# A change to a kernel

A Trainium2 kernel in raw Bass. Each change is traced through the code before it is run; then its result is given, and at the end why.

## The inputs

From the reference program:

~~~python
D_MODEL = 1024
BATCH = 1
SEQ = 256
DEPTH = 2
D_MIX = D_MODEL
D_CONV = D_MIX // 4
D_LRU = D_MIX // 4
D_ATTN = D_MIX // 2
CONV_KERNEL = 31
LRU_HEADS = 4
LRU_HEAD_DIM = D_LRU // LRU_HEADS
LRU_CONV = 4
LRU_C = 8.0
HEAD_DIM = 64
N_Q_HEADS = D_ATTN // HEAD_DIM
N_KV_HEADS = 2
GQA_REP = N_Q_HEADS // N_KV_HEADS
KV_DIM = N_KV_HEADS * HEAD_DIM
WINDOW = 128
BLOCK = 128
REL_BUCKETS = 32
REL_MAX_DIST = 128
D_FF = 2816
ALPHA = (2.0 * DEPTH) ** 0.25
BETA = (8.0 * DEPTH) ** -0.25
LN_EPS = 1e-5
D_IN = 2 * D_CONV + 2 * D_LRU + D_ATTN + 2 * KV_DIM
DEPTH_2 = 1
GRID_W = 64
CTX_LEN = 256
ATT_HEADS = 8
ATT_KV_HEADS = 2
ATT_GROUPS = ATT_HEADS // ATT_KV_HEADS
ATT_DIM = ATT_HEADS * HEAD_DIM
KV_DIM_2 = ATT_KV_HEADS * HEAD_DIM
ROPE_BASE = 10000.0
ATT_SCALE = HEAD_DIM ** -0.5
NEG_INF = -1e30
RWKV_HEADS = 8
RWKV_DIM = RWKV_HEADS * HEAD_DIM
DECAY_LORA = 64
ICL_LORA = 64
GATE_LORA = 128
GN_EPS = 64e-5
N_EXPERTS = 32
TOP_K = 4
D_EXPERT = D_MODEL
SWIGLU_LIMIT = 7.0
def setup_inputs(seed=0):
    out = dict(first_inputs(seed))
    for name, value in second_inputs(seed + 1).items():
        if name != "x":
            out[name + "_2"] = value
    return out
def setup_inputs(seed=0):
    import zlib
    import numpy as np
    out = dict(_drawn_inputs(seed))
    spreads = {}
    factors = {'conv_dw_b': 3.121,
     'conv_ln_b': 4.797,
     'lru_ba': 6.479,
     'lru_bx': 8.0,
     'attn_sinks': 8.0,
     'g_post_ffn_2': 4.015,
     'att_sinks_2': 8.0,
     'w2_f_2': 3.088,
     'ln_x_b_2': 3.653,
     'b_router_2': 2.857,
     'b_gate_up_2': 8.0,
     'b_down_2': 8.0}
    for name, (base, spread) in spreads.items():
        noise = np.random.default_rng([zlib.crc32(name.encode()), seed]).standard_normal(out[name].shape)
        drawn = base * np.exp(spread * noise) if base else spread * noise
        out[name] = jnp.asarray(drawn.astype(out[name].dtype))
    for name, factor in factors.items():
        out[name] = (out[name] * factor).astype(out[name].dtype)
    return out
~~~

## The kernel

This version passes the check below. Parts that the changes do not touch are left out, as marked.

~~~python
from contextlib import ExitStack
import math
import numpy as np
import concourse.bass as bass
from concourse import mybir
F32 = mybir.dt.float32
BF16 = mybir.dt.bfloat16
I32 = mybir.dt.int32
ALU = mybir.AluOpType
ACT = mybir.ActivationFunctionType
AX = mybir.AxisListType
P = 128
T = 256
D = 1024
KD = D // P
LAYERS = 2
F = 2816
FCH = F // 256
TAPS, LTAPS = 31, 4
HEADS = 8
BLK = 2048
RING = 6
ALPHA = (2.0 * LAYERS) ** 0.25
LN_EPS = 1e-5
# ... lines 25 to 27 left out
EXPERTS = 32
CAP = 64
PASSES = T // CAP
EXTRA = 16
CH = 64
# ... lines 33 to 38 stand in the diff
ADA_PART = 6
LAYER_BLOCKS = 2 * FFN_BLOCKS + IN_BLOCKS + OUT_BLOCKS
TURN_BLOCKS = LAYER_BLOCKS + 2 * ADA_PART
# ... lines 42 to 44 left out
ADA0 = LAYERS * LAYER_BLOCKS
PROJ0 = ADA0 + ADA_BLOCKS
# ... lines 47 to 49 left out
BLOCKS = MOE0 + EXPERTS * EXPERT_BLOCKS
# ... lines 51 to 74 left out
def constants():
# ... lines 76 to 113 left out
    slot = np.arange(P) % 64
# ... lines 115 to 118 left out
        both = np.concatenate([strict, incl], 1) * 1.0
# ... lines 120 to 130 left out
def bass_two_blocks(nc, weights, vectors, consts, x_t, ctx_t, moe_bias, out, stop=99):
    ctx = ExitStack()
    with ctx:
        def sb(name, shape, dt=F32):
            return ctx.enter_context(nc.sbuf_tensor(name, shape, dt))
        def sem(name):
            return ctx.enter_context(nc.semaphore(name))
        ps = ctx.enter_context(nc.psum_tensor("ps", [P, 8, 512], F32))
# ... lines 139 to 141 left out
        X = sb("X", [P, KD, T])
        EPS2 = sb("EPS2", [P, 4])
        arena = sb("arena", [P, 30868])
        rel_scratch = nc.dram_tensor("rel_scratch", [HEADS, P, 384], F32, kind="Internal").ap()
        def V(name, i=0, n=None):
            at, m = VEC[name]
            return vec[:, at + i:at + i + (1 if n is None else n)]
        def C(name):
            at, m = CON[name]
            return con[:, at:at + m]
        ident = C("ident")
        def area(start, *shape):
            n = int(np.prod(shape))
            a = arena[:, start:start + n]
            if len(shape) == 1:
                return a, start + n
            names = "abcd"[:len(shape)]
# ... lines 159 to 165 stand in the diff
        U, o = area(o, 14, T)
        YP, o = area(o, 2, TAPS - 1 + T)
# ... lines 168 to 174 left out
        YC, o = area(o, KD, T)
# ... lines 176 to 181 left out
        DN, o = area(o, HEADS, 2)
        LC, o = area(o, 2 * LAYERS)
# ... lines 184 to 196 stand in the diff
        ZR, _ = area(8192, 15, NSEQ, T + 2)
        G, _ = area(15932, 16, T)
# ... lines 199 to 262 left out
        turns = EXPERTS + EXTRA + 1
# ... lines 264 to 295 left out
        T3a, _ = area(22016, 3 * D // 2)
# ... lines 297 to 299 left out
        XT, _ = area(26260, 2, D)
        GR, _ = area(28308, D)
        GB, _ = area(29332, KD, P)
# ... lines 303 to 312 stand in the diff
        score_shifted, exp_ready, prob_ready = sem("score_shifted"), sem("exp_ready"), sem("prob_ready")
        pt_ready, pt_copied = sem("pt_ready"), sem("pt_copied")
        attn_ready, attn_copied = sem("attn_ready"), sem("attn_copied")
        lru_in, lru_gates, lru_acts, lru_m2 = sem("lru_in"), sem("lru_gates"), sem("lru_acts"), sem("lru_m2")
        lru_mult, lru_done = sem("lru_mult"), sem("lru_done")
        conv_ready, cmean_ready, cc_ready, csq_ready = (sem(n) for n in ("conv_ready", "cmean_ready", "cc_ready", "csq_ready"))
        cvar_ready, cstd_ready, cnorm_ready, conv_done = (sem(n) for n in ("cvar_ready", "cstd_ready", "cnorm_ready", "conv_done"))
# ... lines 320 to 356 left out
        LB = [l * TURN_BLOCKS for l in range(LAYERS)]
# ... lines 358 to 368 left out
        def _(sp):
            sp.dma_start(X[:, :, :], x_t).then_inc(x_loaded, 16)
            sp.dma_start(vec[:, :], vectors).then_inc(vec_loaded, 16)
            sp.dma_start(con[:, :], consts).then_inc(con_loaded, 16)
# ... lines 373 to 377 left out
            for b in range(RING, ordered * RING):
                sp.wait_ge(block_used, b - RING + 1)
                sp.dma_start(ring[:, b % RING, :], weights[stored(b), :, :]).then_inc(slot_loaded[b % RING], 16)
            with sp.Fori(ordered, rounds) as r:
                for s in range(RING):
                    sp.wait_ge(block_used, r * RING + (s - RING + 1))
                    sp.dma_start(ring[:, s, :], weights[r * RING + s, :, :]).then_inc(slot_loaded[s], 16)
            for b in range(rounds * RING, nblk):
                sp.wait_ge(block_used, b - RING + 1)
# ... lines 387 to 389 left out
            with sp.If(extra > 0):
                with sp.Fori(0, extra) as t:
                    who = sp.value_load(WHO[0:1, bass.ds(t, 1)], min_val=0, max_val=EXPERTS - 1)
                    for j in range(EXPERT_BLOCKS):
                        b = BLOCKS + j
                        sp.wait_ge(block_used, t * EXPERT_BLOCKS + (b - RING + 1))
# ... lines 396 to 398 left out
        def _(pool):
            pool.wait_ge(rv_ready, 1)
            pool.dma_start(rel_scratch, RV[0:HEADS, :].unsqueeze(1).broadcast_to([HEADS, P, 384])).then_inc(rv_stored, 16)
            pool.wait_ge(rv_stored, 16)
            for h in range(HEADS):
                band = bass.AP(rel_scratch.tensor, h * P * 384 + 127, [[383, P], [1, 256]])
# ... lines 405 to 411 stand in the diff
            nc.gpsimd.memset(TR[:, :, :], 1.0).then_inc(tri_one, 1)
            pool.wait_ge(tri_one, 1)
            nc.gpsimd.affine_select(out=TR[:, :, :], in_=TR[:, :, :], compare_op=ALU.is_gt, fill=0.0, base=0,
# ... lines 415 to 418 left out
        def _(pe):
            mm = nc.tensor.matmul
            def loaded(b):
                if isinstance(b, int):
# ... lines 423 to 430 stand in the diff
                        if which == 0 and J is not None:
                            pe.wait_ge(hidden_ready, J)
                        w = ring[:, s, :].rearrange("p (k n) -> p k n", k=KD)
# ... lines 434 to 474 stand in the diff
                    pe.wait_ge(act_step, ACT_STEP["silc_ready"])
                for some, place in ((range(4), 0), (range(4, 6), 2 * (q % 2))):
                    for i in some:
                        loaded(base + i)
                    for k in range(KD):
                        for i in some:
                            g = i % 4 + place
                            last = mm(ps[32 * g:32 * g + 32, bank, (i // 4) * T:(i // 4 + 1) * T], SILP[:, k, 0:32], W(base + i, KD)[:, k, :],
                                      start=(k == 0), stop=(k == KD - 1))
                            if k == KD - 1:
                                last.then_inc(block_used, 1)
            def mixer(l):
                base = LB[l] + FFN_BLOCKS
                for b in range(IN_BLOCKS):
                    loaded(base + b)
                    if b >= 4:
                        pe.wait_ge(u_copied, l * IN_BLOCKS + b - 3)
                    w = W(base + b, KD)
# ... lines 493 to 498 stand in the diff
                pe.wait_ge(u_copied, (l + 1) * IN_BLOCKS)
                for n in range(2):
                    last = nc.tensor.transpose(ps[:, 4, n * P:(n + 1) * P], U[:, 13, n * P:(n + 1) * P], ident)
                last.then_inc(vt_ready, 1)
                pe.wait_ge(lru_in, l + 1)
                for which in range(2):
# ... lines 505 to 508 left out
                for h in range(HEADS):
                    g, t = divmod(h, 4)
                    if h >= 4:
                        pe.wait_ge(score_read, l * HEADS + h - 3)
# ... lines 513 to 520 left out
                for t in range(2):
                    last = mm(ps[:, 4, 0:T], C("ones_c"), CV[:, t, :], start=(t == 0), stop=(t == 1))
                last.then_inc(cmean_ready, 1)
                pe.wait_ge(csq_ready, l + 1)
# ... lines 525 to 530 stand in the diff
                for q in range(6):
                    if q == 3:
# ... lines 533 to 535 left out
                    for i in range(4):
                        n = 4 * q + i
                        last = nc.tensor.transpose(ps[:, 4 + (q + 1) % 4, i * P:(i + 1) * P], SC[:, n // 3, n % 3, :], ident)
                    last.then_inc(pt_ready, 1)
                pe.wait_ge(pt_copied, (l + 1) * 6)
# ... lines 541 to 547 stand in the diff
                ada_rows(2 * l + 1, 6)
                if l == LAYERS - 1:
                    pe.wait_ge(ada_copied, 2 * LAYERS)
                    turned = ps[:, 7, 0:96].rearrange("p (q i f s) -> p q i f s", q=4, i=6, f=2)
                    picks = ident.rearrange("p (a b e) -> p a b e", a=2, b=2)[:, :, :, 0:2]
                    for f in range(2):
                        for q in range(2 * LAYERS):
                            mm(turned[:, q, 0:4, f, :], ADR[:, q * T + f * P:q * T + (f + 1) * P], picks.rearrange("p a b e -> p (a b) e"),
                               start=True, stop=True)
                        for h in range(2):
# ... lines 558 to 575 stand in the diff
                return slice(hp * 64, hp * 64 + 64)
            def second():
                pe.wait_ge(act_step, ACT_STEP["h_sq"])
                for k in range(KD):
                    last = mm(ps[:, 7, :], C("ones_d"), HSQ[:, k, :, :].rearrange("p s t -> p (s t)"), start=(k == 0), stop=(k == KD - 1))
                last.then_inc(pe_step, 1)
                pe.wait_ge(dve_step, DVE_STEP["h_ready"])
                for b in range(PROJ_BLOCKS):
                    loaded(PROJ0 + b)
                    w = W(PROJ0 + b, KD)
                    for f in range(2):
# ... lines 587 to 591 left out
                        dst = ps[:, c % 8, :].rearrange("p (s t) -> p s t", s=2)
# ... lines 593 to 600 left out
                    if 2 * b + 1 < ZT:
                        last.then_inc(block_used, 1)
                    else:
                        pe.wait_ge(tile_done, PROJ_BLOCKS)
                        pe.sem_inc(block_used, 1)
# ... lines 606 to 652 left out
                for d in range(2):
# ... lines 654 to 662 left out
                    for m in range(4):
# ... lines 664 to 709 left out
                        for x, c in enumerate(pair):
# ... lines 711 to 728 left out
                            for p in range(4):
                                for hp in range(2):
                                    dst = ps[two(hp), 7, p * CH:(p + 1) * CH]
                                    mm(dst, BK[two(hp), 0, p, :], UU[two(hp), p, :], start=True, stop=False)
                                    last = mm(dst, BK[two(hp), 1, p, :], VM[two(hp), c, p, :], start=False, stop=True)
                            if i >= 4:
                                for p in range(4):
                                    for hp in range(2):
                                        dst = ps[two(hp), 6, p * CH:(p + 1) * CH]
# ... lines 738 to 785 left out
            def moe():
# ... lines 787 to 827 left out
                def expert(E):
                    def products(bank, stationary, chooser, column, first):
# ... lines 830 to 832 left out
                        for k in range(KD):
                            for half in range(2):
# ... lines 835 to 839 left out
                                if k % 4 == 3:
                                    last.then_inc(block_used, 1)
# ... lines 842 to 869 left out
                    combine(EXPERTS)
# ... lines 871 to 877 stand in the diff
            for l in range(LAYERS):
                ffn(2 * l, LB[l])
                ln(3 * l)
                mixer(l)
                ln(3 * l + 1)
                ffn(2 * l + 1, LB[l] + FFN_BLOCKS + IN_BLOCKS + 2 * ADA_PART + OUT_BLOCKS)
                ln(3 * l + 2)
# ... lines 885 to 887 left out
        def _(act):
            A = nc.scalar.activation
            def ffn(n, base):
                def silu(used, buf, prev):
                    act.wait_ge(block_used, used)
                    if prev is not None:
                        act.wait_ge(hidden_ready, prev + 1)
                    A(SG[:, buf, :, :].rearrange("p f t -> p (f t)"), ps[:, 4 + buf, :], ACT.Silu).then_inc(silu_ready, 1)
                J0 = n * FCH
                silu(base + 1, J0 % 2, J0 - 1 if n else None)
# ... lines 898 to 908 stand in the diff
                half = slice(64 * (q % 2), 64 * (q % 2) + 64)
                at = 4 * T + (q // 2) * T
                A(ADR[half, at:at + T], ps[half, bank, T:2 * T], ACT.Copy).then_inc(ada_copied, 1)
            def mixer(l):
                for b in range(IN_BLOCKS):
                    act.wait_ge(block_used, LB[l] + FFN_BLOCKS + b + 1)
# ... lines 915 to 917 left out
                    elif b == 2:
                        A(XB[:, :, LTAPS - 1:], src, ACT.Copy).then_inc(u_copied, 1)
                    else:
                        A(U[:, 2 * b:2 * b + 2, :], src, ACT.Copy).then_inc(u_copied, 1)
                act.wait_ge(vt_ready, l + 1)
                A(VT[:, :, :].rearrange("p a b -> p (a b)"), ps[:, 4, 0:2 * P], ACT.Copy).then_inc(vt_copied, 1)
# ... lines 924 to 938 left out
                A(CQ[:, :, :], CV[:, :, :], ACT.Square).then_inc(csq_ready, 1)
                act.wait_ge(cvar_ready, l + 1)
                A(ST[:, 1, 0:T], ps[:, 4, T:2 * T], ACT.Sqrt, bias=EPS2[:, 0:1]).then_inc(cstd_ready, 1)
                act.wait_ge(lru_m2, l + 1)
                A(LR[:, 4, :, :], LR[:, 3, :, :], ACT.Sqrt).then_inc(lru_mult, 1)
                for q in range(6):
                    act.wait_ge(pt_ready, l * 6 + q + 1)
# ... lines 946 to 952 stand in the diff
                    A(ADT[:, :], ps[:, 7, 0:96], ACT.Copy).then_inc(ada_kept, 1)
                act.wait_ge(cnorm_ready, l + 1)
                for t in range(2):
# ... lines 956 to 962 stand in the diff
                last.then_inc(act_step, 1)
                act.wait_ge(pe_step, PE_STEP["h_ms"])
                A(RS[:, :, :].rearrange("p s t -> p (s t)"), ps[:, 7, :], ACT.Sqrt, bias=EPS2[:, 1:2]).then_inc(act_step, 1)
                for c in range(ZT):
                    if c % 2 == 0:
                        act.wait_ge(tile_done, c // 2 + 1)
                    else:
                        act.wait_ge(block_used, PROJ0 + c // 2 + 1)
# ... lines 971 to 974 left out
                    if c < 4:
                        A(QA[:, c, :], src[:, 1, :], ACT.Identity, bias=b).then_inc(z_copied, 1)
                    elif c < 6:
                        A((KA, VA)[c - 4][:, :, :], src, ACT.Identity, bias=b).then_inc(z_copied, 1)
                    elif c < 21:
                        s0 = 0 if 10 <= c < 20 else 1
                        A(ZR[:, c - 6, s0:2, 1:T + 1], src[:, s0:2, :], ACT.Identity, bias=b).then_inc(z_copied, 1)
                    else:
                        A(G[:, c - 21, :], src[:, 1, :], ACT.Sigmoid, bias=b).then_inc(z_copied, 1)
                act.wait_ge(pe_step, PE_STEP["vk_done"])
                A(VK[:, :, :].rearrange("p a b -> p (a b)"), ps[:, 5, :], ACT.Copy).then_inc(act_step, 1)
                for n in range(2):
# ... lines 987 to 989 left out
                    for q in range(8):
# ... lines 991 to 993 left out
                        A(P2[:, q, :, :].rearrange("p a b -> p (a b)"), ps[:, 4 + q % 4, :], ACT.Copy).then_inc(p2_copied, 1)
                    act.wait_ge(at_done, n + 1)
                    A(AT[:, :, n * P:(n + 1) * P], ps[:, 0, :].rearrange("p (a b) -> p a b", a=4), ACT.Copy).then_inc(at_copied, 1)
                act.wait_ge(dve_step, DVE_STEP["kk_raw"])
                A(BF[:, :, :], KK[:, :, :], ACT.Square).then_inc(act_step, 1)
                A(SH[:, 12, :, :], SH[:, 12, :, :], ACT.Tanh).then_inc(act_step, 1)
                act.wait_ge(pe_step, PE_STEP["kk_sum"])
                A(BF[:, :, :], ps[:, 1:5, :], ACT.Sqrt).then_inc(act_step, 1)
                act.wait_ge(pe_step, PE_STEP["vm_done"])
                A(VM[:, :, :, :].rearrange("p (b c) d e -> p b (c d e)", b=4), ps[:, 4:8, :], ACT.Copy).then_inc(act_step, 1)
                for d in range(2):
# ... lines 1005 to 1018 left out
                    for m in range(4):
# ... lines 1020 to 1029 left out
                        for x in range(2):
# ... lines 1031 to 1034 left out
                            A(UU[:, :, :].rearrange("p a b -> p (a b)"), ps[:, 3, 256:512], ACT.Copy).then_inc(uu_ready, 1)
                A(SH[:, 14, 1, :], SH[:, 14, 1, :], ACT.Sigmoid).then_inc(act_step, 1)
                act.wait_ge(dve_step, DVE_STEP["y_centred"])
                A(YQ[:, :, :], YO[:, :, :], ACT.Square).then_inc(act_step, 1)
                act.wait_ge(pe_step, PE_STEP["y_var"])
                A(YQ[:, :, :].rearrange("p (b a) t -> p b (a t)", b=2), ps[:, 2:4, :], ACT.Sqrt, bias=EPS2[:, 2:3]).then_inc(act_step, 1)
                act.wait_ge(block_used, OUT0 + OUT_BLOCKS)
                A(MH[:, :, :].rearrange("p (b a) t -> p b (a t)", a=2), ps[:, 0:4, :], ACT.Square).then_inc(act_step, 1)
                act.wait_ge(pe_step, PE_STEP["mix_ms"])
                A(RS[:, 0, :], ps[:, 4, 0:T], ACT.Sqrt, bias=EPS2[:, 1:2]).then_inc(act_step, 1)
                act.wait_ge(dve_step, DVE_STEP["xm_ready"])
                A(MH[:, :, :], X[:, :, :], ACT.Square).then_inc(act_step, 1)
                act.wait_ge(pe_step, PE_STEP["f_ms"])
                A(RS[:, 1, :], ps[:, 5, 0:T], ACT.Sqrt, bias=EPS2[:, 1:2]).then_inc(act_step, 1)
            def moe():
                act.wait_ge(tok_done, 1)
                A(HT[:, :, :].rearrange("p n d -> p (n d)"), ps[:, 0:4, :].rearrange("p b n -> p (b n)"), ACT.Copy).then_inc(tok_copied, 1)
                act.wait_ge(tok_done, 2)
                A(XT[:, :, :].rearrange("p n d -> p (n d)"), ps[:, 4:8, :].rearrange("p b n -> p (b n)"), ACT.Copy).then_inc(tok_copied, 1)
                act.wait_ge(tok_done, 3)
                A(GR[:, :], ps[:, 1:3, :].rearrange("p b n -> p (b n)"), ACT.Copy).then_inc(tok_copied, 1)
                act.wait_ge(dve_step, DVE_STEP["lg_shift"])
                A(EX[:, :, :], EX[:, :, :], ACT.Exp).then_inc(act_step, 1)
                def tokens(E1):
                    act.wait_ge(gather_done, E1)
                    A(XE[:, :, :].rearrange("p k n -> p (k n)"), ps[:, 2, :], ACT.Copy).then_inc(xe_ready, 1)
                act.sem_inc(yb_ready, 1)
                tokens(1)
                def expert(E, used):
                    for c in range(2):
                        act.wait_ge(clipped, E * 2 + (c + 1))
                        act.wait_ge(glu_done, E * 2 + (c + 1))
                        A(SGM[:, :], TG[:, :], ACT.Sigmoid, scale=1.702).then_inc(sigm_ready, 1)
                        if c == 0:
                            act.wait_ge(pt_turned, E + 1)
                            A(PTE[:, :, :].rearrange("p n s -> p (n s)"), ps[:, 6, 0:2 * P], ACT.Copy).then_inc(pte_ready, 1)
                    tokens(E + 2)
                    act.wait_ge(act_turned, E + 1)
                    A(AT_[:, :, :].rearrange("p k n -> p (k n)"), ps[:, 4, :], ACT.Copy).then_inc(actt_ready, 1)
                    act.wait_ge(block_used, used + EXPERT_BLOCKS)
                    A(YBE[:, :], ps[:, 5, :], ACT.Copy).then_inc(yb_ready, 1)
# ... lines 1076 to 1083 left out
                for n in range(2):
                    last = A(SS[:, n:n + 1], SS[:, n:n + 1], ACT.Sqrt, bias=EPS2[:, 1:2], scale=1.0 / D)
                last.then_inc(act_step, 1)
# ... lines 1087 to 1104 stand in the diff
        def _(dve):
            v = nc.vector
            chain = [0]
            def link(ins):
                chain[0] += 1
                ins.then_inc(dve_chain, 1)
                dve.wait_ge(dve_chain, chain[0])
            acc8 = ps[:, 0:4, :].rearrange("p b (a t) -> p (b a) t", a=2)
            def ffn(n, base):
                def hidden(J1, buf, used):
                    dve.wait_ge(silu_ready, J1)
                    dve.wait_ge(block_used, used)
                    v.tensor_tensor(HF[:, buf, :, :].rearrange("p f t -> p (f t)"), ps[:, 6 + buf, :],
                                    SG[:, buf, :, :].rearrange("p f t -> p (f t)"), ALU.mult).then_inc(hidden_ready, 1)
                J0 = n * FCH
                hidden(J0 + 1, J0 % 2, base + 2)
# ... lines 1121 to 1142 stand in the diff
                for j in range(TAPS):
                    for t in range(2):
                        w = V(f"dw_w{l}", t * TAPS + j)
                        if j == 0:
                            last = v.tensor_scalar(CV[:, t, :], YP[:, t, 0:T], w, V(f"dw_b{l}", t), ALU.mult, ALU.add)
# ... lines 1148 to 1150 left out
                dve.sem_inc(conv_ready, 1)
                dve.wait_ge(u_copied, l * IN_BLOCKS + 3)
# ... lines 1153 to 1160 left out
                dve.sem_inc(lru_in, 1)
                dve.wait_ge(bias_loaded, 16 * 2 * HEADS)
                for h in range(HEADS):
                    dve.wait_ge(score_ready, l * HEADS + h + 1)
                    v.scalar_tensor_tensor(out=SC[:, h, :, :].rearrange("p a b -> p (a b)"), in0=ps[:, h % 4, 0:3 * P], scalar=0.125,
                                           in1=BT[:, h, :, :].rearrange("p a b -> p (a b)"),
                                           op0=ALU.mult, op1=ALU.add).then_inc(score_read, 1)
                dve.wait_ge(score_read, (l + 1) * HEADS)
# ... lines 1169 to 1175 left out
                v.tensor_tensor(SC[:, :, :, :].rearrange("p h a b -> p (h a) b"), SC[:, :, :, :].rearrange("p h a b -> p (h a) b"),
                                MM[:, :, :].rearrange("p h a -> p (h a)").unsqueeze(2).broadcast_to([P, HEADS * 3, P]),
                                ALU.subtract).then_inc(score_shifted, 1)
                dve.wait_ge(cmean_ready, l + 1)
                link(v.tensor_copy(ST[:, 2, 0:T], ps[:, 4, 0:T]))
                v.tensor_tensor(CV[:, :, :], CV[:, :, :], ST[:, 2, 0:T].unsqueeze(1).broadcast_to([P, 2, T]), ALU.subtract).then_inc(cc_ready, 1)
# ... lines 1182 to 1200 left out
                v.tensor_tensor(YC[:, 2:4, :], LR[:, 6, :, :], LR[:, 7, :, :], ALU.mult).then_inc(lru_done, 1)
                dve.wait_ge(cstd_ready, l + 1)
                link(v.reciprocal(ST[:, 3, 0:T], ST[:, 1, 0:T]))
# ... lines 1204 to 1210 stand in the diff
                v.memset(RESET[:, :, 0:1], 0.0)
                dve.wait_ge(ada_kept, 1)
                link(v.tensor_tensor(ADA[:, :, :], ADT[:, :].rearrange("p (c s) -> p c s", s=2),
                                     V("b_ada", 0, 48).unsqueeze(2).broadcast_to([P, 48, 2]), ALU.add))
                for s_ in range(2):
                    link(v.scalar_tensor_tensor(out=GS[:, :, s_], in0=ADA[:, 8:16, s_], scalar=1.0, in1=V("g_pre_mix", 0, 8), op0=ALU.add, op1=ALU.mult))
                link(v.tensor_tensor(GP, ADA[:, 16:24, 1], V("g_post_mix", 0, 8), ALU.mult))
# ... lines 1218 to 1228 left out
                for t in range(5):
                    src, dst = (QA[:, t, :], QR[:, t, :]) if t < 4 else (KA[:, 1, :], KR[:, 1, :])
# ... lines 1231 to 1234 left out
                for c in range(15):
                    s0 = 0 if 4 <= c < 14 else 1
                    z = ZR[:, c, s0:2, :]
                    dst = SH[:, c, s0:2, :]
# ... lines 1239 to 1243 left out
                for n in range(2):
# ... lines 1245 to 1257 left out
                    v.tensor_tensor(s3, s3, MX.unsqueeze(2).broadcast_to([P, HEADS, 512]), ALU.subtract).then_inc(s2_shifted, 1)
# ... lines 1259 to 1262 left out
                    v.tensor_tensor(s3, s3, DN2.unsqueeze(2).broadcast_to([P, HEADS, 512]), ALU.mult).then_inc(s2_prob, 1)
# ... lines 1264 to 1273 left out
                for d in range(2):
# ... lines 1275 to 1317 left out
                    for m in range(4):
# ... lines 1319 to 1347 left out
                        for x in range(2):
# ... lines 1349 to 1352 left out
                            if i >= 4:
                                dst = YO_at(c)
# ... lines 1355 to 1402 left out
            def moe():
# ... lines 1404 to 1486 left out
                dve.sem_inc(extra_ready, 1)
                def expert(E, used):
                    dve.wait_ge(block_used, used)
                    select(SELD, E, seld_ready)
                    for c in range(2):
                        dve.wait_ge(block_used, used + (4 * c + 4))
# ... lines 1493 to 1515 left out
                for n in range(2):
                    v.tensor_tensor_reduce(out=HT[:, n, :], in0=YT[:, n, :], in1=YT[:, n, :], scale=1.0, scalar=0.0, op0=ALU.mult, op1=ALU.add, accum_out=SS[:, n:n + 1]).then_inc(y_sum, 1)
                dve.wait_ge(y_sum, 2)
                dve.sem_inc(dve_step, 1)
# ... lines 1520 to 1525 left out
            v.memset(EPS2[:, 0:1], LN_EPS)
            v.memset(EPS2[:, 1:2], RMS_EPS)
            v.memset(EPS2[:, 2:3], GN_EPS)
            v.memset(YP[:, :, 0:TAPS - 1], 0.0)
# ... lines 1530 to 1537 stand in the diff
            link(v.tensor_tensor(LT[:, 2, :], LT[:, 2, :], LT[:, 1, :], ALU.mult))
            link(v.tensor_tensor(LT[:, 3, :], LT[:, 2, :], LT[:, 2, :], ALU.mult))
# ... lines 1540 to 1544 left out
            link(v.tensor_scalar(LT[:, 5, :], V("lam", 0, 2 * LAYERS), -1.0, 0.0, ALU.mult, ALU.max))
            link(v.scalar_tensor_tensor(out=LT[:, 5, :], in0=LT[:, 4, :], scalar=2.0, in1=LT[:, 5, :], op0=ALU.mult, op1=ALU.add))
            link(v.tensor_scalar(LC[:, :], LT[:, 5, :], -8.0, None, ALU.mult))
            link(v.tensor_scalar(LN_[:, :], LT[:, 5, :], 8.0, None, ALU.mult))
            dve.wait_ge(rel_ready, 1)
# ... lines 1550 to 1560 stand in the diff
    f = {k: np.asarray(v) for k, v in inputs.items()}
    def cols(a):
        a = np.ascontiguousarray(a).reshape(-1, P)
        return a.T
    def rows(a):
        a = np.asarray(a).reshape(1, -1)
        return np.broadcast_to(a, (P, a.shape[1]))
# ... lines 1568 to 1591 left out
        for which, w in ((0, f["lru_wa"][l]), (1, f["lru_wx"][l])):
# ... lines 1593 to 1601 left out
    W = np.zeros((BLOCKS, P, BLK), np.float32)
# ... lines 1603 to 1630 left out
    bias = np.concatenate([b, b, b], 0)
# ... lines 1632 to 1683 left out
~~~

## The check

Each version is built for the chip and then run in the instruction-level simulator with its race detector on. The run must end, and the outputs must be finite and agree with the reference within bounds. A version can fail by a data race, a semaphore race, a deadlock, NaN or inf, wrong values, a read of memory that it has not written, or a refusal by the build. The simulator fills memory that was never written with NaN and refuses most reads of bytes that still belong to an earlier tile.

## Change 1, to the kernel above

~~~diff
--- before.py
+++ after.py
@@ -33,6 +33,7 @@
 NSEQ = 2
 ZT = 37
 FFN_BLOCKS = 3 * FCH
+LN_ACT, LN_DVE = 12, 4
 IN_BLOCKS = 7
 OUT_BLOCKS = 4
 ADA_BLOCKS = 24
@@ -159,7 +160,7 @@
             return a.rearrange("p (" + " ".join(names) + ") -> p " + " ".join(names),
                                **{k: s for k, s in zip(names[1:], shape[1:])}), start + n
         o = 0
-        XS, o = area(o, KD, T)
+        XH, o = area(o, 2, D)
         ST, o = area(o, 4, 512)
         SG, o = area(o, 2, 2, T)
         HF, o = area(o, 2, 2, T)
@@ -184,13 +185,15 @@
         LN_, o = area(o, 2 * LAYERS)
         LT, o = area(o, 6, 2 * LAYERS)
         RV, o = area(o, 384)
-        ZERO, o = area(o, 640)
+        RES, o = area(o, 2, P)
+        BS, o = area(o, 2, 2, 6)
+        MV, o = area(o, 2, 2)
+        SD, o = area(o, 4)
+        RD, o = area(o, 2)
         ADR, o = area(o, 6 * T)
         ADT, o = area(o, 96)
         first_end = o
         assert o <= 30868
-        zero16 = ZERO[:, :].bitcast(BF16)
-        zl, zr = zero16[:, 0:P], zero16[:, P:P + 512]
         H, _ = area(0, KD, NSEQ, T)
         HSQ, _ = area(4096, KD, NSEQ, T)
         SH, _ = area(0, 15, NSEQ, T)
@@ -303,10 +306,10 @@
         slot_loaded = [sem(f"slot_loaded{i}") for i in range(RING)]
         block_used = sem("block_used")
         vec_loaded, con_loaded, x_loaded = sem("vec_loaded"), sem("con_loaded"), sem("x_loaded")
-        zero_ready = sem("zero_ready")
+        pads_zeroed, res_ready = sem("pads_zeroed"), sem("res_ready")
         silu_ready, hidden_ready = sem("silu_ready"), sem("hidden_ready")
-        sum_ready, mean_ready, centred, squared = (sem(n) for n in ("sum_ready", "mean_ready", "centred", "squared"))
-        var_ready, std_ready, x_ready = sem("var_ready"), sem("std_ready"), sem("x_ready")
+        acc_half, var_ready, std_ready = sem("acc_half"), sem("var_ready"), sem("std_ready")
+        xh_ready, xt_done, xa_ready, xd_ready = (sem(n) for n in ("xh_ready", "xt_done", "xa_ready", "xd_ready"))
         u_copied = sem("u_copied")
         vt_ready, vt_copied = sem("vt_ready"), sem("vt_copied")
         score_ready, score_read = sem("score_ready"), sem("score_read")
@@ -405,7 +408,8 @@
                 own = bass.AP(rel_scratch.tensor, h * P * 384 + 127 + P, [[383, P], [1, P]])
                 pool.dma_start(BT[:, h, 0, :], own).then_inc(bias_loaded, 16)
                 pool.dma_start(BT[:, h, 1:3, :].rearrange("p a b -> p (a b)"), band).then_inc(bias_loaded, 16)
-            pool.wait_ge(x_ready, 6)
+            pool.wait_ge(xa_ready, 6 * LN_ACT)
+            pool.wait_ge(xd_ready, 6 * LN_DVE)
             pool.dma_start(H[:, :, 0, :], ctx_t).then_inc(ctx_loaded, 16)
             pool.wait_ge(dve_step, DVE_STEP["f_ready"])
             pool.dma_start(BR[0:96, :], moe_bias).then_inc(bias_in, 16)
@@ -423,8 +427,20 @@
                     pe.wait_ge(slot_loaded[b % RING], 16 * (b // RING + 1))
             def W(b, k):
                 return ring[:, b % RING, :].rearrange("p (k n) -> p k n", k=k)
+            def x_column(m, k):
+                if m == 0:
+                    return
+                if k < 4:
+                    pe.wait_ge(xa_ready, (m - 1) * LN_ACT + KD + k + 1)
+                else:
+                    pe.wait_ge(xd_ready, (m - 1) * LN_DVE + k - 3)
+            def residual(which, halves):
+                for n in halves:
+                    for k in range(KD):
+                        mm(ps[:, 2 * n + k // 4, (k % 4) * P:(k % 4 + 1) * P], X[:, k, n * P:(n + 1) * P], RES[:, which, :],
+                           start=(k % 4 == 0), stop=False, skip_group_check=True)
             def ffn(n, base):
-                def chunk_gate_up(slot, turns, J, buf):
+                def chunk_gate_up(slot, turns, J, buf, m=None):
                     for which in range(2):
                         s = (slot + which) % RING
                         pe.wait_ge(slot_loaded[s], turns[which])
@@ -434,41 +450,43 @@
                         dst = ps[:, 4 + 2 * which + buf, :].rearrange("p (f t) -> p f t", f=2)
                         for f in range(2):
                             for k in range(KD):
+                                if m is not None and which == 0 and f == 0:
+                                    x_column(m, k)
                                 last = mm(dst[:, f, :], w[:, k, f * P:(f + 1) * P], X[:, k, :],
                                           start=(k == 0), stop=(k == KD - 1))
                         last.then_inc(block_used, 1)
-                def chunk_down(slot, turn, J1, buf):
+                def chunk_down(slot, turn, J1, buf, ends=False):
                     pe.wait_ge(slot_loaded[slot % RING], turn)
                     pe.wait_ge(hidden_ready, J1 + 1)
                     w = ring[:, slot % RING, :].rearrange("p (f n) -> p f n", f=2)
-                    for f in range(2):
-                        for d in range(KD):
-                            last = mm(acc8[:, d, :], w[:, f, d * P:(d + 1) * P], HF[:, buf, f, :],
-                                      start=False, stop=False, skip_group_check=True)
+                    for half in range(2):
+                        for f in range(2):
+                            for c in range(2):
+                                last = mm(ps[:, 2 * half + c, :], HF[:, buf, f, half * P:(half + 1) * P], w[:, f, c * 512:(c + 1) * 512],
+                                          start=False, stop=False, skip_group_check=True)
+                        if ends and half == 0:
+                            last.then_inc(acc_half, 1)
                     last.then_inc(block_used, 1)
-                for b in range(4):
-                    mm(ps[:, b, :], zl, zr, start=True, stop=False, skip_group_check=True)
                 J0 = n * FCH
+                m = 3 * (n // 2) + 2 * (n % 2)
                 def turn(b):
                     return 16 * (b // RING + 1)
-                chunk_gate_up(base, [turn(base), turn(base + 1)], J0 if n else None, J0 % 2)
+                chunk_gate_up(base, [turn(base), turn(base + 1)], J0 if n else None, J0 % 2, m)
+                residual(0, range(2))
                 with pe.Fori(0, (FCH - 1) // 2) as i:
                     for h in range(2):
                         b = base + 2 + 3 * h
                         chunk_gate_up(b, [i * 16 + turn(b), i * 16 + turn(b + 1)], i * 2 + (J0 + 1 + h), (J0 + 1 + h) % 2)
                         chunk_down(b + 2, i * 16 + turn(b + 2), i * 2 + (J0 + 1 + h), (J0 + h) % 2)
-                chunk_down(base + 2 + 3 * (FCH - 1), turn(base + 2 + 3 * (FCH - 1)), J0 + FCH, (J0 + FCH - 1) % 2)
+                chunk_down(base + 2 + 3 * (FCH - 1), turn(base + 2 + 3 * (FCH - 1)), J0 + FCH, (J0 + FCH - 1) % 2, True)
             acc8 = ps[:, 0:4, :].rearrange("p b (a t) -> p (b a) t", a=2)
             def ln(m):
-                pe.wait_ge(sum_ready, m + 1)
-                for k in range(KD):
-                    last = mm(ps[:, 4, 0:T], C("ones_d"), X[:, k, :], start=(k == 0), stop=(k == KD - 1))
-                last.then_inc(mean_ready, 1)
-                pe.wait_ge(squared, m + 1)
-                for k in range(KD):
-                    last = mm(ps[:, 5, 0:T], C("ones_d"), XS[:, k, :], start=(k == 0), stop=(k == KD - 1))
-                last.then_inc(var_ready, 1)
-                pe.wait_ge(x_ready, m + 1)
+                for n in range(2):
+                    for h in range(2):
+                        pe.wait_ge(xh_ready, 4 * m + 2 * n + h + 1)
+                        for j in range(4):
+                            last = nc.tensor.transpose(ps[:, 2 * n + h, j * P:(j + 1) * P], XH[:, n, (4 * h + j) * P:(4 * h + j + 1) * P], ident)
+                        last.then_inc(xt_done, 1)
             def ada_rows(q, bank):
                 base = LB[q // 2] + FFN_BLOCKS + IN_BLOCKS + (q % 2) * ADA_PART
                 if q == 0:
@@ -493,6 +511,8 @@
                     dst = ps[:, 4 + b % 4, :].rearrange("p (f t) -> p f t", f=2)
                     for f in range(2):
                         for k in range(KD):
+                            if b == 0 and f == 0:
+                                x_column(3 * l + 1, k)
                             last = mm(dst[:, f, :], w[:, k, f * P:(f + 1) * P], X[:, k, :],
                                       start=(k == 0), stop=(k == KD - 1))
                     last.then_inc(block_used, 1)
@@ -525,6 +545,8 @@
                 for t in range(2):
                     last = mm(ps[:, 4, T:2 * T], C("ones_c"), CQ[:, t, :], start=(t == 0), stop=(t == 1))
                 last.then_inc(cvar_ready, 1)
+                pe.wait_ge(score_read, (l + 1) * HEADS)
+                residual(1, range(2))
                 pe.wait_ge(prob_ready, l + 1)
                 pe.wait_ge(lru_acts, l + 1)
                 pe.wait_ge(ada_copied, 2 * l + 1)
@@ -541,7 +563,7 @@
                 for h in range(HEADS):
                     g, t = divmod(h, 4)
                     for n in range(2):
-                        dst = ps[g * 64:g * 64 + 64, t // 2, (t % 2) * T + n * P:(t % 2) * T + (n + 1) * P]
+                        dst = ps[g * 64:g * 64 + 64, 4 + t // 2, (t % 2) * T + n * P:(t % 2) * T + (n + 1) * P]
                         for j in range(n + 1):
                             last = mm(dst, VT[:, j, g * 64:g * 64 + 64], PT[:, h, n + j, :], start=(j == 0), stop=(j == n))
                 last.then_inc(attn_ready, 1)
@@ -558,18 +580,30 @@
                             last = mm(turned[:, 2 * h:2 * h + 2, 4:6, f, :], ADR[:, (4 + h) * T + f * P:(4 + h) * T + (f + 1) * P], picks,
                                       start=True, stop=True)
                     last.then_inc(ada_turned, 1)
-                pe.wait_ge(attn_copied, l + 1)
-                pe.wait_ge(lru_done, l + 1)
-                pe.wait_ge(conv_done, l + 1)
                 base += IN_BLOCKS + 2 * ADA_PART
+                def out_columns(k, n, ends=False):
+                    for b in range(OUT_BLOCKS):
+                        last = mm(ps[:, 2 * n + b // 2, (b % 2) * 256:(b % 2 + 1) * 256], YC[:, k, n * P:(n + 1) * P], W(base + b, KD)[:, k, :],
+                                  start=False, stop=False, skip_group_check=True)
+                        if ends:
+                            last.then_inc(block_used, 1)
+                    return last
                 for b in range(OUT_BLOCKS):
                     loaded(base + b)
-                    w = W(base + b, KD)
-                    for f in range(2):
-                        for k in range(KD):
-                            last = mm(acc8[:, 2 * b + f, :], w[:, k, f * P:(f + 1) * P], YC[:, k, :],
-                                      start=(k == 0), stop=(k == KD - 1))
-                    last.then_inc(block_used, 1)
+                pe.wait_ge(lru_done, l + 1)
+                for k in (2, 3):
+                    for n in range(2):
+                        out_columns(k, n)
+                pe.wait_ge(conv_done, l + 1)
+                for k in (0, 1):
+                    for n in range(2):
+                        out_columns(k, n)
+                pe.wait_ge(attn_copied, l + 1)
+                for n in range(2):
+                    for k in range(4, KD):
+                        last = out_columns(k, n, n == 1 and k == KD - 1)
+                    if n == 0:
+                        last.then_inc(acc_half, 1)
             def order(d):
                 return list(range(8)) if d == 0 else [3, 2, 1, 0, 7, 6, 5, 4]
             def two(hp):
@@ -871,7 +905,7 @@
             pe.wait_ge(x_loaded, 16)
             pe.wait_ge(vec_loaded, 16)
             pe.wait_ge(con_loaded, 16)
-            pe.wait_ge(zero_ready, 1)
+            pe.wait_ge(res_ready, 1)
             mm(ps[0:HEADS, 7, 0:P], V("rel_bias", 0, HEADS)[0:32, :], C("bucket")[0:32, :],
                start=True, stop=True).then_inc(rel_ready, 1)
             pe.wait_ge(rv_ready, 1)
@@ -898,11 +932,17 @@
                 with act.Fori(0, (FCH - 1) // 2) as i:
                     for h in range(2):
                         silu(i * 6 + (base + 3 + 3 * h), (J0 + 1 + h) % 2, i * 2 + (J0 + h))
-            def ln(m):
-                act.wait_ge(centred, m + 1)
-                A(XS[:, :, :], X[:, :, :], ACT.Square).then_inc(squared, 1)
-                act.wait_ge(var_ready, m + 1)
-                A(ST[:, 0, 0:T], ps[:, 5, 0:T], ACT.Sqrt, bias=EPS2[:, 0:1]).then_inc(std_ready, 1)
+            def ln(m, eps):
+                for n in range(2):
+                    act.wait_ge(var_ready, 2 * m + n + 1)
+                    A(SD[:, n:n + 1], MV[:, n, 1:2], ACT.Sqrt, bias=EPS2[:, eps:eps + 1]).then_inc(std_ready, 1)
+                for n in range(2):
+                    for h in range(2 - n):
+                        act.wait_ge(xt_done, 4 * m + 2 * n + h + 1)
+                        for j in range(4):
+                            k = 4 * h + j
+                            A(X[:, k, n * P:(n + 1) * P], ps[:, 2 * n + h, j * P:(j + 1) * P], ACT.Identity,
+                              scale=V("ln_g", m * KD + k), bias=V("ln_b", m * KD + k)).then_inc(xa_ready, 1)
             def keep_ada(q, bank):
                 act.wait_ge(block_used, LB[q // 2] + FFN_BLOCKS + IN_BLOCKS + (q % 2 + 1) * ADA_PART)
                 A(ADR[:, q * T:(q + 1) * T], ps[:, bank, 0:T], ACT.Copy)
@@ -946,7 +986,7 @@
                     A(PT[:, :, :, :].rearrange("p h a b -> p (h a b)")[:, q * 512:(q + 1) * 512], ps[:, 4 + (q + 1) % 4, :],
                       ACT.Copy).then_inc(pt_copied, 1)
                 act.wait_ge(attn_ready, l + 1)
-                A(YC[:, 4:8, :].rearrange("p (b a) t -> p b (a t)", a=2), ps[:, 0:2, :], ACT.Copy).then_inc(attn_copied, 1)
+                A(YC[:, 4:8, :].rearrange("p (b a) t -> p b (a t)", a=2), ps[:, 4:6, :], ACT.Copy).then_inc(attn_copied, 1)
                 keep_ada(2 * l + 1, 6)
                 if l == LAYERS - 1:
                     act.wait_ge(ada_turned, 1)
@@ -956,7 +996,8 @@
                     last = A(YC[:, t, :], CV[:, t, :], ACT.Silu, scale=V(f"cln_g{l}", t), bias=V(f"cln_b{l}", t))
                 last.then_inc(conv_done, 1)
             def second():
-                act.wait_ge(x_ready, 6)
+                act.wait_ge(xa_ready, 6 * LN_ACT)
+                act.wait_ge(xd_ready, 6 * LN_DVE)
                 act.wait_ge(ctx_loaded, 16)
                 for s_, src in enumerate((H[:, :, 0, :], X[:, :, :])):
                     last = A(HSQ[:, :, s_, :], src, ACT.Square)
@@ -1087,18 +1128,18 @@
             act.wait_ge(vec_loaded, 16)
             act.wait_ge(silp_zeroed, 1)
             A(SILP[:, :, 0:2], V("c", 0, 16).rearrange("p (k s) -> p k s", s=2), ACT.Silu).then_inc(act_step, 1)
-            act.wait_ge(zero_ready, 1)
+            act.wait_ge(pads_zeroed, 1)
             A(LT[:, 0, :], V("lam", 0, 2 * LAYERS), ACT.Abs).then_inc(lam_abs, 1)
             act.wait_ge(lam_abs, 1)
             A(LT[:, 1, :], LT[:, 0, :], ACT.Exp, scale=-1.0).then_inc(lam_exp, 1)
             act.wait_ge(lam_exp, 1)
             for l in range(LAYERS):
                 ffn(2 * l, LB[l])
-                ln(3 * l)
+                ln(3 * l, 3)
                 mixer(l)
-                ln(3 * l + 1)
+                ln(3 * l + 1, 0)
                 ffn(2 * l + 1, LB[l] + FFN_BLOCKS + IN_BLOCKS + 2 * ADA_PART + OUT_BLOCKS)
-                ln(3 * l + 2)
+                ln(3 * l + 2, 3)
             second()
             moe()
         @block.vector
@@ -1121,22 +1162,25 @@
                 with dve.Fori(0, (FCH - 1) // 2) as i:
                     for h in range(2):
                         hidden(i * 2 + (J0 + 2 + h), (J0 + 1 + h) % 2, i * 6 + (base + 4 + 3 * h))
-            def ln(m, scale, used):
-                dve.wait_ge(block_used, used)
-                link(v.tensor_scalar(XS[:, :, :], acc8, scale, None, ALU.mult))
-                v.scalar_tensor_tensor(out=X[:, :, :], in0=X[:, :, :], scalar=ALPHA, in1=XS[:, :, :],
-                                       op0=ALU.mult, op1=ALU.add).then_inc(sum_ready, 1)
-                dve.wait_ge(mean_ready, m + 1)
-                link(v.tensor_copy(ST[:, 2, 0:T], ps[:, 4, 0:T]))
-                v.tensor_tensor(X[:, :, :], X[:, :, :], ST[:, 2, 0:T].unsqueeze(1).broadcast_to([P, KD, T]),
-                                ALU.subtract).then_inc(centred, 1)
-                dve.wait_ge(std_ready, m + 1)
-                link(v.reciprocal(ST[:, 3, 0:T], ST[:, 0, 0:T]))
-                dve.wait_ge(squared, m + 1)
-                link(v.tensor_tensor(X[:, :, :], X[:, :, :], ST[:, 3, 0:T].unsqueeze(1).broadcast_to([P, KD, T]), ALU.mult))
-                for k in range(KD):
-                    last = v.tensor_scalar(X[:, k, :], X[:, k, :], V("ln_g", m * KD + k), V("ln_b", m * KD + k), ALU.mult, ALU.add)
-                last.then_inc(x_ready, 1)
+            def ln(m, used):
+                for n in range(2):
+                    if n == 0:
+                        dve.wait_ge(acc_half, m + 1)
+                    else:
+                        dve.wait_ge(block_used, used)
+                    v.bn_stats(BS[:, n, 0, :], ps[:, 2 * n, :])
+                    link(v.bn_stats(BS[:, n, 1, :], ps[:, 2 * n + 1, :]))
+                    v.bn_aggr(MV[:, n, :], BS[:, n, :, :]).then_inc(var_ready, 1)
+                    dve.wait_ge(std_ready, 2 * m + n + 1)
+                    link(v.reciprocal(RD[:, n:n + 1], SD[:, n:n + 1]))
+                    for h in range(2):
+                        v.tensor_scalar(XH[:, n, h * 512:(h + 1) * 512], ps[:, 2 * n + h, :], MV[:, n, 0:1], RD[:, n:n + 1],
+                                        ALU.subtract, ALU.mult).then_inc(xh_ready, 1)
+                dve.wait_ge(xt_done, 4 * m + 4)
+                for j in range(4):
+                    k = 4 + j
+                    v.tensor_scalar(X[:, k, P:2 * P], ps[:, 3, j * P:(j + 1) * P], V("ln_g", m * KD + k), V("ln_b", m * KD + k),
+                                    ALU.mult, ALU.add).then_inc(xd_ready, 1)
             def mixer(l):
                 dve.wait_ge(u_copied, l * IN_BLOCKS + 2)
                 link(v.tensor_tensor(YP[:, :, TAPS - 1:], U[:, 0:2, :], U[:, 2:4, :], ALU.mult))
@@ -1204,7 +1248,8 @@
                 v.tensor_tensor(CV[:, :, :], CV[:, :, :], ST[:, 3, 0:T].unsqueeze(1).broadcast_to([P, 2, T]), ALU.mult).then_inc(cnorm_ready, 1)
             dve.sem_inc(hidden_ready, 1)
             def second():
-                dve.wait_ge(x_ready, 6)
+                dve.wait_ge(xa_ready, 6 * LN_ACT)
+                dve.wait_ge(xd_ready, 6 * LN_DVE)
                 v.memset(ZR[:, :, :, 0:1], 0.0)
                 v.memset(ZR[:, :, :, T + 1:T + 2], 0.0).then_inc(dve_step, 1)
                 link(v.memset(RESET[:, :, :], 1.0))
@@ -1530,8 +1575,11 @@
             v.memset(XB[:, :, 0:LTAPS - 1], 0.0)
             v.memset(RV[0:HEADS, :], NEG)
             v.memset(SILP[:, :, 0:32], 0.0).then_inc(silp_zeroed, 1)
-            link(v.memset(ZERO[:, :], 0.0))
-            dve.sem_inc(zero_ready, 1)
+            v.memset(EPS2[:, 3:4], 4.0 * LN_EPS).then_inc(pads_zeroed, 1)
+            dve.wait_ge(con_loaded, 16)
+            for which in range(2):
+                last = v.tensor_scalar(RES[:, which, :], ident, (2.0 * ALPHA, ALPHA)[which], None, ALU.mult)
+            last.then_inc(res_ready, 1)
             dve.wait_ge(lam_exp, 1)
             link(v.tensor_scalar(LT[:, 2, :], LT[:, 1, :], 2.0, None, ALU.add))
             link(v.reciprocal(LT[:, 2, :], LT[:, 2, :]))
@@ -1550,11 +1598,11 @@
             v.tensor_copy(RV[0:HEADS, P:2 * P], ps[0:HEADS, 7, 0:P]).then_inc(rv_ready, 1)
             for l in range(LAYERS):
                 ffn(2 * l, LB[l])
-                ln(3 * l, 0.5, LB[l] + FFN_BLOCKS)
+                ln(3 * l, LB[l] + FFN_BLOCKS)
                 mixer(l)
-                ln(3 * l + 1, 1.0, LB[l] + FFN_BLOCKS + IN_BLOCKS + 2 * ADA_PART + OUT_BLOCKS)
+                ln(3 * l + 1, LB[l] + FFN_BLOCKS + IN_BLOCKS + 2 * ADA_PART + OUT_BLOCKS)
                 ffn(2 * l + 1, LB[l] + FFN_BLOCKS + IN_BLOCKS + 2 * ADA_PART + OUT_BLOCKS)
-                ln(3 * l + 2, 0.5, LB[l + 1] if l + 1 < LAYERS else PROJ0)
+                ln(3 * l + 2, LB[l + 1] if l + 1 < LAYERS else PROJ0)
             second()
             moe()
 def _lay_out(inputs):
~~~

### Trace

1. The hunks in order.
- Constants: `LN_ACT, LN_DVE = 12, 4`.
- Arena: `XS` (8·256 = 2048 columns) becomes `XH` (2·1024 = 2048). `ZERO` (640) becomes `RES` 256, `BS` 24, `MV` 4, `SD` 4, `RD` 2.
- Semaphores: the old ln set is replaced by `pads_zeroed, res_ready, acc_half, var_ready, std_ready, xh_ready, xt_done, xa_ready, xd_ready`.
- Pool: waits for 72 and 24 before writing `H`.
- PE: `x_column`, `residual`, token-major `chunk_down` into banks 0-3, transposes in `ln`, attention output moved to banks 4-5, token-major output projection.
- ACT: `ln(m, eps)`, attention copy from banks 4-5, `second` waits, `pads_zeroed`.
- DVE: bn_stats `ln`, `second` waits, `RES` setup, eps column 3.

2. Space: 290 columns replace 640, so `first_end` falls. `XH` keeps the old `XS` size, so later offsets up to `RV` do not move. `ADR` and `ADT` move down by 350. Their readers use names.

3. Counts. ACT per ln: n=0 gives h in 0,1, 4 each, 8; n=1 gives `range(1)`, 4. Total 12 = LN_ACT. DVE: 4 columns k=4..7 of n=1. Total 4. `x_column(m,k)` for k<4 waits (m-1)·12+8+k+1, the n=1 write of column k; ACT writes the n=0 half earlier. For k≥4 it waits xd (m-1)·4+k-3, but the n=0 half of k≥4 is ACT increments 5..8 of that ln. The waits for k=0..3 came first on PE and demand 9..12, so those are covered. Only `which == 0 and f == 0` waits; later matmuls follow in PE order.

4. m in ffn: n=0 gives 0, n=1 gives 2, n=2 gives 3, n=3 gives 5. ln indices are 0,1,2,3,4,5 and ffn n=1 follows ln(1), so it should wait for (m-1)=1: yes. n=2 follows ln 2, n=3 follows ln 4. The mixer uses 3l+1: l=0 waits ln 0, l=1 waits ln 3. Correct.

5. Residual into banks 0-3 after ln's transposes. Does any reader of banks 0-3 remain? ACT reads `ps[:, 2n+h]` for n=0 and n=1,h=0, DVE reads bank 3. Before `residual(0, …)` PE has waited xa up to (m-1)·12+12 and xd up to (m-1)·4+4, all readers done. For m=0, banks 0-3 are unused; `RES` is ready by `pe.wait_ge(res_ready, 1)`. The first matmul per bank has `start=(k % 4 == 0)`: k=0 starts bank 2n, k=4 starts bank 2n+1. start clears the whole bank's bits; k=1..3 write other columns with clear bits and overwrite. Good, on all 128 partitions.

6. Residual arithmetic: out = X[:,k,tokens].T @ (c·I): out[token, feature] = c·x. Output columns (k%4)·128 of bank 2n+k//4 are feature k·128. The down product: lhsT `HF[:, buf, f, half]` (K=128 hidden, M=128 tokens), rhs `w[:, f, c*512…]`, bank 2·half+c, N=512. Same layout. Scale: old ALPHA·x + 0.5·y; new 2ALPHA·x + y, twice it, so variance ×4 and eps ×4: `EPS2[:,3:4]=4·LN_EPS`. ln eps 3 for m=0,2,3,5, eps 0 for mixer ln. Mixer residual ALPHA with scale 1. Correct.

7. Does the loaded weight row precision matter? `X` and weights are both float32 as before. Transpose of float32 into float32 PSUM, legal as used already with `ident`.

8. LN on PE: `XH` ready counts 4m+2n+h+1; DVE issues n=0 h=0,1, n=1 h=0,1. The transposes write bank 2n+h, which DVE's `tensor_scalar` read for that same (n,h) and completed by its increment. Is there a bank conflict? Bank 2n+h is read by bn_stats earlier in DVE. Bank 0 transposes run while DVE reads bank 1: different. For n=0, PE runs the later down matmuls for half 1 in banks 2,3 while DVE reads 0,1. `acc_half` fires after half 0's last matmul; PE completes in order. Count: one per ln, in ffn `ends` only in the final `chunk_down`, in the mixer at n==0, so value m+1. Correct order by ln.

9. Transpose clears bits? A float32 transpose with default start acts in its own bank; nothing accumulates after until residual starts the bank.

10. DVE hazards. `v.bn_stats(BS[:, n, 0])` without link, then link on the second: waiting on `dve_chain` for the second; the first is earlier on an in-order queue. `bn_stats` of 512 elements fits one bank. `bn_aggr` increments `var_ready`; ACT takes Sqrt, then `std_ready`. DVE reads `MV` in `tensor_scalar` after waiting `std_ready`, which ACT raised after `var_ready`: ordered. `RD` is linked. In the passing code `last.then_inc` covers earlier DVE instructions similarly. `bn_aggr` receives [P,2,6]; the aggregate mean and variance over equal counts are right.

11. `XH` reuse in the next ln: DVE writes after PE transposes of the previous ln; DVE waited `xt_done` 4m+4. `SD[:, n]` next write by ACT follows DVE's reciprocal? ACT waits `var_ready` of next m, later on DVE. `BS` rewrite is DVE order with `std_ready` implying bn_aggr done.

12. X writes versus readers. ACT writes X n=0 half after `xt_done` 4m+1. PE readers of X (residual, gates) precede on PE, in order. In the mixer, `residual(1)` reads X before the transposes. Does DVE or ACT read X otherwise? Not before `second`. DVE writing X half n=1 after `xt_done`: fine. ACT and DVE write disjoint columns.

13. Is bank 3 shared by ACT and DVE? ACT reads banks 0,1,2; DVE bank 3. Yes separate.

14. Mixer `residual(1)` writes banks 0-3 while scores used `ps[:, h % 4]`: it waits `score_read` (l+1)·8. LRU gates use left-out banks in 505 to 508; then `lru_acts` is waited after `residual(1)`, so could ACT still be reading gates in banks 0-3?ACT's visible `lru` work is unseen at the gate lines. The next statements in the score loop write banks 0-3 for h=0..3 with no printed wait on the gates, and `lru_acts` is waited just before the transposes into banks 4-7, so the printed lines place the gates outside 0-3. Lines 505 to 508 are left out, so this is not claimed as proof. Residual start bits: bank 2n and 2n+1 as in step 5.

15. Attention output in banks 4-5. Transposes use bank 4+(q+1)%4 = 5,6,7,4,5,6, and PE waits `pt_copied` (l+1)·6 before them. The mean and variance of bank 4 are read before q=3's transposes (wait lines left out, unchanged). `ada_rows(…, 6)` uses bank 6, `turned` bank 7. ACT reads `ps[:, 4:6]` after `attn_ready`. The next ffn writes bank 4 only after `x_column`, which follows ACT's copy and `keep_ada` in ACT order. Correct.

16. Output projection: `loaded` for all four blocks before any is released. RING = 6, and block base+3 needs `block_used` ≥ base-2, already met by the ada blocks. No cycle. `ends` gives four increments at n=1,k=7, so `block_used` reaches the DVE wait of LB+…+OUT_BLOCKS. Order of waits: `lru_done` (DVE), `conv_done` (ACT, after `attn_copied` and `keep_ada`, which depend only on issued PE work), then `attn_copied`. DVE's `cnorm_ready` does not depend on the outputs. No deadlock. YC chunks: 0,1 conv, 2,3 lru, 4-7 attention, each read after its semaphore.

17. Start-up. DVE raises `pads_zeroed`, waits `con_loaded`, raises `res_ready`, then waits `lam_exp`, which ACT raises after `pads_zeroed`. PE waits `res_ready`, then `rel_ready`. No cycle. The removed `link` ordered the memsets on DVE; later links on LT follow the `RV` memset before `tensor_copy(RV…)`. EPS2 column 3 is written before ACT's wait.

18. Into `second`: pool writes H over arena 0-4095 at stride (XH and ST). It waits xa 72 and xd 24; those imply all transposes of XH and all DVE reads. ACT's HSQ over SG, HF, U waits both too. PE's next write of banks 0-3 follows `h_ready`. `ADT` moves down 350 columns and DVE reads it in `second`; the area for `RS` is left out, so whether it touches the new place cannot be settled here.

19. Operand legality: `bn_stats` reads one PSUM bank of 512 float32; `tensor_scalar` has two [P,1] pointer scalars of float32, same dtype as the Trainium skill's VectorE page requires; ACT takes scale and bias as [P,1] pointers. One PSUM input per instruction.

20. Weighing: no certain fault emerges. The riskiest new access is the next residual's start over banks 0-3 after ACT and DVE read the transposes; `x_column` closes it by demanding xa +12 and xd +4 first. The residual doubt is the moved `ADT` against unseen areas. The forecast is a pass.

Verdict before the run: it passes the check (chance of passing: 77 in 100).

### Result

The version passed the check. It also gave the right result on a Trainium2 chip.

## Why change 1 passed

A near version failed with a data race:

~~~text
PsumBankConflict: PSUM bank conflict (core 0): Activation READ(ps) and the earlier DVE READ(ps) both use PSUM bank 2, partitions 0-31, and nothing orders them: the earlier instruction is DVE instruction #62 and engine Activation is only synchronized with DVE instructions through #59.
[cut]
~~~

From that version to this one:

~~~diff
--- before.py
+++ after.py
@@ -431,9 +431,8 @@
                 if m == 0:
                     return
-                h, j = divmod(k, 4)
-                if j < 2:
-                    pe.wait_ge(xa_ready, (m - 1) * LN_ACT + KD + 2 * h + j + 1)
+                if k < 4:
+                    pe.wait_ge(xa_ready, (m - 1) * LN_ACT + KD + k + 1)
                 else:
-                    pe.wait_ge(xd_ready, (m - 1) * LN_DVE + 2 * h + j - 1)
+                    pe.wait_ge(xd_ready, (m - 1) * LN_DVE + k - 3)
             def residual(which, halves):
                 for n in halves:
@@ -939,7 +938,7 @@
                     A(SD[:, n:n + 1], MV[:, n, 1:2], ACT.Sqrt, bias=EPS2[:, eps:eps + 1]).then_inc(std_ready, 1)
                 for n in range(2):
-                    for h in range(2):
+                    for h in range(2 - n):
                         act.wait_ge(xt_done, 4 * m + 2 * n + h + 1)
-                        for j in range(2 if n else 4):
+                        for j in range(4):
                             k = 4 * h + j
                             A(X[:, k, n * P:(n + 1) * P], ps[:, 2 * n + h, j * P:(j + 1) * P], ACT.Identity,
@@ -1178,10 +1177,9 @@
                         v.tensor_scalar(XH[:, n, h * 512:(h + 1) * 512], ps[:, 2 * n + h, :], MV[:, n, 0:1], RD[:, n:n + 1],
                                         ALU.subtract, ALU.mult).then_inc(xh_ready, 1)
-                for h in range(2):
-                    dve.wait_ge(xt_done, 4 * m + 2 + h + 1)
-                    for j in range(2, 4):
-                        k = 4 * h + j
-                        v.tensor_scalar(X[:, k, P:2 * P], ps[:, 2 + h, j * P:(j + 1) * P], V("ln_g", m * KD + k), V("ln_b", m * KD + k),
-                                        ALU.mult, ALU.add).then_inc(xd_ready, 1)
+                dve.wait_ge(xt_done, 4 * m + 4)
+                for j in range(4):
+                    k = 4 + j
+                    v.tensor_scalar(X[:, k, P:2 * P], ps[:, 3, j * P:(j + 1) * P], V("ln_g", m * KD + k), V("ln_b", m * KD + k),
+                                    ALU.mult, ALU.add).then_inc(xd_ready, 1)
             def mixer(l):
                 dve.wait_ge(u_copied, l * IN_BLOCKS + 2)
~~~

The place most open to breakage is the end of `ln`, where ACT and DVE both read transposed PSUM banks to write `X`. The near version split n=1 by column inside each bank. ACT took j = 0, 1 of banks 2 and 3 (`for j in range(2 if n else 4)`), and DVE took j = 2, 3 of the same banks (`ps[:, 2 + h, ...]`), each waiting only on PE's `xt_done`.

Its message names two reads of bank 2, with ACT synchronized through DVE #59 but not #62. The pair is likely ACT's affine and one of DVE's two bank-2 affines.

The passing version splits by bank. `for h in range(2 - n)` leaves ACT bank 2 alone for n=1, and DVE reads only `ps[:, 3, ...]` there. DVE's earlier reads of bank 2, by `bn_stats` and the `XH` `tensor_scalar`, precede ACT through `xh_ready`, the transposes and `xt_done`.

The deciding rule is in the message and in the Trainium skill's PSUM page: unordered accesses by two engines to one bank and quadrant can collide, reads against reads and disjoint columns included. That page measured it as a chip error; the near version on a chip is not run.

The trace in hindsight. Step 13 decided it: in the final affine ACT reads banks 0, 1, 2 and DVE bank 3. It leaves out DVE's earlier reads of banks 0 to 2; step 8's chain, where each `xh_ready` follows DVE's last read of that bank, covers them. Recounted: 8 + 4 = 12 and 4 per ln, 290 columns for 640, output blocks base-2; all agree. One step is false: step 17 says that PE waits `rel_ready`, but PE raises it with its matmul (`.then_inc(rel_ready, 1)`), DVE waits for it, and PE next waits `rv_ready`; there is still no cycle. Step 20 ranked the next residual as riskiest, while the near run broke at the place step 13 closed in a line.

Step 14 (gate banks) and step 18 (moved `ADT`) rested on left-out lines, and step 7's weight dtype was a guess. The pass leaves no failure from them in the simulator, and the chip run was right.

To carry over. When two engines share the evacuation of PSUM, list the banks each reads between the same semaphores: splitting by columns within a bank can collide even for two reads, so split by bank or order the reads.
